# A change to a kernel

A Trainium2 kernel in raw Bass. Each change is traced through the code before it is run; then its result is given, and at the end why.

## The inputs

From the reference program:

~~~python
D_MODEL = 1024
BATCH = 1
SEQ = 256
DEPTH = 2
N_MIXERS = 2
HEAD_DIM = 64
N_HEADS = D_MODEL // HEAD_DIM
N_RWKV = (DEPTH + 1) // 2
N_MOBA = DEPTH // 2
DECAY_LORA = max(32, int(round(1.8 * D_MODEL ** 0.5 / 32)) * 32)
AAA_LORA = max(32, int(round(1.8 * D_MODEL ** 0.5 / 32)) * 32)
GATE_LORA = max(32, int(round(0.6 * D_MODEL ** 0.8 / 32)) * 32)
GN_EPS = HEAD_DIM * 1e-5
MOBA_BLOCK = 256
MOBA_TOPK = 3
Q_CHUNK = 128
ROPE_THETA = 10000.0
D_FF = -(-8 * D_MODEL // (3 * 256)) * 256
ALPHA = (2 * DEPTH) ** 0.25
BETA = (8 * DEPTH) ** -0.25
LN_EPS = 1e-5
DEPTH_2 = 1
N_MEM = 256
CONV_CH = D_MODEL
CONV_WIDTH = 31
N_HEADS_2 = 8
HEAD_DIM_2 = D_MODEL // N_HEADS_2
ATTN_W = N_HEADS_2 * HEAD_DIM_2
IDX_HEADS = 8
IDX_DIM = 64
TOPK_MAX = 256
Q_BLOCK = 128
X_HEADS = 4
X_HEAD_DIM = 128
X_W = X_HEADS * X_HEAD_DIM
D_FF_2 = 4 * D_MODEL
EPS = 1e-6
IN_SIZES = (CONV_CH, CONV_CH, ATTN_W, ATTN_W, ATTN_W, IDX_HEADS * IDX_DIM, IDX_DIM, IDX_HEADS, D_MODEL, D_MODEL)
def setup_inputs(seed=0):
    out = dict(first_inputs(seed))
    for name, value in second_inputs(seed + 1).items():
        if name != "x":
            out[name + "_2"] = value
    return out
def setup_inputs(seed=0):
    import zlib
    import numpy as np
    out = dict(_drawn_inputs(seed))
    spreads = {}
    factors = {'rwkv_w1': 5.401,
     'rwkv_w2': 5.311,
     'rwkv_a0': 4.056,
     'rwkv_k_k': 5.147,
     'rwkv_k_a': 3.688,
     'rwkv_gn_g': 3.933,
     'rwkv_gn_b': 6.626,
     'norm_mix_g_2': 3.373,
     'b_gate_2': 8.0,
     'conv_b_2': 3.853,
     'conv_ln_g_2': 7.099,
     'conv_ln_b_2': 7.965,
     'norm_x_g_2': 8.0,
     'norm_mem_g_2': 8.0,
     'norm_ffn_g_2': 9.617,
     'norm_final_g_2': 8.093}
    for name, (base, spread) in spreads.items():
        noise = np.random.default_rng([zlib.crc32(name.encode()), seed]).standard_normal(out[name].shape)
        drawn = base * np.exp(spread * noise) if base else spread * noise
        out[name] = __import__('jax').numpy.asarray(drawn.astype(out[name].dtype))
    for name, factor in factors.items():
        out[name] = (out[name] * factor).astype(out[name].dtype)
    return out
~~~

## The kernel

This version passes the check below. Parts that the changes do not touch are left out, as marked.

~~~python
from contextlib import ExitStack
import numpy as np
import concourse.bass as bass
from concourse import mybir
F32 = mybir.dt.float32
F32R = mybir.dt.float32r
ALU = mybir.AluOpType
ACT = mybir.ActivationFunctionType
AX = mybir.AxisListType.X
C = 1024
T = 256
KT = 8
# ... lines 13 to 74 left out
NPA = NLOW + 18048
# ... lines 76 to 87 left out
RING = (EARLY + ['wo0', 'wo1', 'wo2', 'wo3', 'mkA'] + ffn_names(0, 11, 'gu') + ['mkB']
        + ['mv0s', 'mv1s', 'ln1', 'mq0', 'mk0s', 'mq1', 'mk1s', 'mq2', 'mk2s', 'mv2s', 'mv3s', 'mq3', 'mk3s',
           'mo0', 'mo1', 'mo2', 'mo3', 'mvA'] + ffn_names(1, 11, 'gu') + ['mvB', 'ln3']
# ... lines 91 to 109 left out
H_AT = {'y': 0, 'ln0': 4, 'ln1': 8, 'mo': 12, 'ln2': 16, 'nmix': 20, 'ao': 24, 'co': 28, 'mx': 32, 'nx': 36, 'xo': 52, 'nffn': 54}
# ... lines 111 to 115 left out
def build(nc, a, out):
    ctx = ExitStack()
    with ctx:
        CB = ctx.enter_context(nc.sbuf_tensor("CB", [128, NCST], F32))
        VB = ctx.enter_context(nc.sbuf_tensor("VB", [128, len(VECS) * 8], F32))
        RG = ctx.enter_context(nc.sbuf_tensor("RG", [128, 5, 2048], F32))
        Hb = ctx.enter_context(nc.sbuf_tensor("Hb", [128, 2048], F32))
        with nc.sbuf_tensor("SL", [128, 2048], F32R) as SL, nc.sbuf_tensor("XH", [128, 2048], F32R) as XH:
            pass
        Sb = ctx.enter_context(nc.sbuf_tensor("Sb", [128, 2048], F32))
        Xb = ctx.enter_context(nc.sbuf_tensor("Xb", [128, 2048], F32))
        KX = ctx.enter_context(nc.sbuf_tensor("KX", [128, 4, 256], F32))
        VX = ctx.enter_context(nc.sbuf_tensor("VX", [128, 2, 512], F32))
        ST = ctx.enter_context(nc.sbuf_tensor("ST", [128, 512], F32))
        HV = ctx.enter_context(nc.sbuf_tensor("HV", [128, 32], F32))
        with nc.sbuf_tensor("PA", [128, NPA], F32) as PA:
            pass
        AHL = ctx.enter_context(nc.sbuf_tensor("AHL", [128, 2, 2048], F32R))
        AH, AL = AHL[:, 0, :], AHL[:, 1, :]
        WW = ctx.enter_context(nc.sbuf_tensor("WW", [128, 2 * NW, 2048], F32R))
        WH = [WW[:, n, :] for n in (2, 0, 4)]
        WL = [WW[:, n, :] for n in (3, 1, 5)]
        with nc.sbuf_tensor("PF", [128, 2048], F32) as PF, nc.sbuf_tensor("HH", [128, 2, 512], F32R) as HH, \
# ... lines 139 to 144 stand in the diff
        def sem(n):
            return ctx.enter_context(nc.semaphore(n))
        s_vo, s_ao, s_go = sem("dve_own"), sem("act_own"), sem("pool_own")
        s_gb = sem("mix_gains_in")
        s_vec0, s_x1 = sem("mu_in"), sem("xT1_in")
        s_vec, s_x, s_mem, s_cst, s_p2, s_xres, s_out = (
            sem(n) for n in ("vec_in", "xT_in", "mem_in", "const_in", "w2a2_in", "x_in", "out_done"))
        s_ring = [sem(f"ring{i}_in") for i in range(5)]
        s_hi, s_lo, s_wdone = sem("w_hi"), sem("w_lo"), sem("w_used")
        s_mix, s_lora, s_low, s_vp, s_vv = (sem(n) for n in ("mixed", "lora_mm", "lora_out", "vproj_mm", "v_out"))
        s_kr, s_dz, s_dt, s_mid, s_ee = (sem(n) for n in ("kr_mm", "decay_mm", "decay_tanh", "decay_mid", "decay_exp"))
        s_kq, s_nm, s_nr, s_rs_, s_gr, s_gk = (sem(n) for n in ("k_sq", "k_norm_mm", "k_norm", "r_out", "r_decayed", "k_decayed"))
        s_ks, s_yp, s_bm, s_bv = (sem(n) for n in ("k_scaled", "rk_out", "bonus_mm", "bonus_out"))
        s_mkv, s_mkvo, s_mt, s_mte = sem("mem_mm"), sem("mem_out"), sem("memT_mm"), sem("memT_out")
        s_at, s_ad, s_fm, s_gt, s_gta, s_gtg = (sem(n) for n in ("form_out", "form_unit", "form_mm", "gate_mm", "gate_out", "gate_pool"))
        s_tu, s_tua, s_iw, s_wt, s_ix, s_xz = (sem(n) for n in ("turn_mm", "turn_out", "inv_w_mm", "inv_w", "inv_xz_mm", "inv_xz"))
        s_rh, s_rr, s_sv, s_sa, s_st, s_ss = (sem(n) for n in ("rhs_mm", "rhs", "solve_mm", "solved", "state_mm", "state"))
        s_ou, s_yy, s_zero = sem("y_mm"), sem("y_out"), sem("zeroed")
        s_g1, s_g2, s_g3, s_g4, s_yn = (sem(n) for n in ("gn_centred", "gn_sq", "gn_var", "gn_std", "y_normed"))
        s_sq, s_rv, s_rsd, s_rr_, s_nv, s_na = (sem(n) for n in ("rms_sq", "rms_var", "rms_std", "rms_rstd", "rms_out0", "rms_out1"))
        s_tr, s_tca, s_tcv, s_th, s_tl = (sem(n) for n in ("chan_mm", "chan_act", "chan_dve", "act_hi", "act_lo"))
# ... lines 166 to 173 left out
        s_rw, s_rc, s_pm, s_rp, s_v2 = (sem(n) for n in ("rope_raw", "rope_cos", "rope_mm", "rope_out", "moba_v"))
        s_sc, s_mx, s_ex, s_pn, s_pt, s_pta, s_pv, s_oa = (sem(n) for n in (
# ... lines 176 to 286 left out
        QQ = take(2048).rearrange("p (k t) -> p k t", k=8)
        KK = take(2048).rearrange("p (k t) -> p k t", k=8)
        V2 = take(2048).rearrange("p (t c) -> p t c", t=2)
        OT = take(2048).rearrange("p (k t) -> p k t", k=8)
        raw = [take(512) for _ in range(2)]
        rc = [take(512) for _ in range(2)]
        TMP = take(3072)
        OTf = OT.rearrange("p k t -> p (k t)")
        cosb = cst('cos').unsqueeze(1).broadcast_to([128, 2, 256])
        sinb = cst('sin').unsqueeze(1).broadcast_to([128, 2, 256])
        take = area(PH, 0)
        UB = take(8 * 286).rearrange("p (k t) -> p k t", k=8)
        CV = take(2048).rearrange("p (k t) -> p k t", k=8)
        Q3 = take(2048).rearrange("p (k t) -> p k t", k=8)
        K3 = take(2048).rearrange("p (k t) -> p k t", k=8)
        V3 = take(2048).rearrange("p (t c) -> p t c", t=2)
        GC = take(2048).rearrange("p (k t) -> p k t", k=8)
        GA = take(2048).rearrange("p (k t) -> p k t", k=8)
        TM3 = take(3072)
        WI = take(16)
        SC = take(384)
        sgb = [TM3[:, i * 512:(i + 1) * 512] for i in range(2)]
        QI = TM3[:, 1024:2048].rearrange("p (k t) -> p k t", k=4)
        KI = TM3[:, 2048:2304]
# ... lines 311 to 317 stand in the diff
        class Att:
            def __init__(self, at, nh, q, k, v, outp, od, scale, causal, tmp, banks, mask):
                self.at, self.nh, self.q, self.k, self.v, self.outp, self.od = at, nh, q, k, v, outp, od
                self.scale, self.causal, self.banks, self.mask = scale, causal, banks, mask
                self.W = 384 if causal else 512
                self.Sm = v3(tmp[:, 0:768], 384) if causal else None
                o = 768 if causal else 0
                self.P = v3(tmp[:, o:o + 3 * self.W], self.W)
                self.PT = v3(tmp[:, 2048:2048 + 2 * self.W], self.W)
                self.sp = [(0, 128), (128, 384)] if causal else [(0, 256), (256, 512)]
                self.blocks = [(0, 0), (128, 128), (256, 256)] if causal else [(0, 0), (128, 256), (256, 128), (384, 384)]
                self.st = ST[:, 64:88].rearrange("p (s n) -> p s n", n=8)
        A1 = Att(0, 16, lambda h: QQ[hp(h), h // 2, :], lambda h: KK[hp(h), h // 2, :], lambda h, s: V2[:, s, h * 64:h * 64 + 64],
                 lambda h: (hp(h), OT[:, h // 2, :], h % 2 == 1), 2, 0.125, True, TMP, (0, 1, 2, 2, 3, 3), cst('cmask'))
        A2 = Att(16, 8, lambda h: Q3[:, h, :], lambda h: K3[:, h, :], lambda h, s: V3[:, s, h * 128:h * 128 + 128],
                 lambda h: (slice(0, 128), Q3[:, h, :], True), 1, 128 ** -0.5, True, TM3, (0, 1, 2, 2, 3, 3), SC)
        XB, XO = (0, 1, 6, 7), (6, 4, 7, 5)
        TURN = {'nx': ((0, 1), (2, 3)), 'nffn': ((2, 3), (6, 4))}
# ... lines 336 to 345 left out
        def sync_program(d):
# ... lines 347 to 411 left out
            for n in range(4):
                piece(f'mo{n}', wcols(a['moba_w_o'], 512 * (n % 2), 512, 4 * (n // 2), 4))
# ... lines 414 to 453 left out
        def mm3(e, o, l, r, start, stop):
            (lh, ll), (rh, rl) = l, r
            e.matmul(o, lh, rh, start=start, stop=False)
            e.matmul(o, lh, rl, start=False, stop=False)
            return e.matmul(o, ll, rh, start=False, stop=stop)
        def act_k(k, two=None):
            h, l = two or (AH, AL)
            return h[:, k * 256:k * 256 + 256], l[:, k * 256:k * 256 + 256]
        def act_kt(k, tt, two=None):
            h, l = two or (AH, AL)
            o = k * 256 + tt * 128
            return h[:, o:o + 128], l[:, o:o + 128]
        def wsl(name, n, k, c0, c1):
            s = W[name] % NW
            return v3(WH[s], n)[:, k, c0:c1], v3(WL[s], n)[:, k, c0:c1]
        def tensor_program(e):
            def split_ready(name):
                e.wait_ge(s_lo, W[name] + 1)
            def chan_piece(name, b, m, ready=None, two=None):
                for k in range(8):
                    if ready is not None and k % 2 == 0:
                        e.wait_ge(s_tl, ready + k // 2 + 1)
                    t = mm3(e, PS[b][:, m * 256:(m + 1) * 256], wsl(name, 256, k, m * 128, m * 128 + 128), act_k(k, two), k == 0, k == 7)
# ... lines 477 to 482 left out
            def chan_two(name, b0, b1, ready):
                split_ready(name)
                for k in range(8):
                    if k % 2 == 0:
                        e.wait_ge(s_tl, ready + k // 2 + 1)
                    for m, b in enumerate((b0, b1)):
                        t = mm3(e, PS[b][:, m * 256:(m + 1) * 256], wsl(name, 256, k, m * 128, m * 128 + 128), act_k(k), k == 0, k == 7)
                t.then_inc(s_wdone, 1)
            def wide_step(name, b, m, k):
                wh, wl = wsl(name, 256, k, m * 128, m * 128 + 128)
                e.matmul(PS[b][:, :].rearrange("p (a t) -> p a t", a=2), wh, AHL[:, :, k * 256:k * 256 + 256], start=k == 0, stop=False)
                return e.matmul(PS[b][:, 256:512], wl, AH[:, k * 256:k * 256 + 256], start=False, stop=k == 7)
            def wide_piece(name, banks, ready=None):
# ... lines 496 to 500 left out
                else:
                    for k in range(8):
                        if k % 2 == 0:
                            e.wait_ge(s_tl, ready + k // 2 + 1)
# ... lines 505 to 507 left out
            def wide_half(name, banks, tt, ready):
                if tt == 0:
                    split_ready(name)
                for k in range(8):
                    e.wait_ge(s_tl, ready + 8 * tt + k + 1)
                    for m, b in enumerate(banks):
                        wh, wl = wsl(name, 256, k, m * 128, m * 128 + 128)
                        e.matmul(PS[b][:, :].rearrange("p (a t) -> p a t", a=2)[:, :, tt * 128:tt * 128 + 128], wh, AHL[:, :, half_k(k, tt)],
                                 start=k == 0, stop=False)
                        t = e.matmul(PS[b][:, 256 + tt * 128:384 + tt * 128], wl, AH[:, half_k(k, tt)], start=False, stop=k == 7)
# ... lines 518 to 525 left out
            def token_piece(name, b, tt, kp, nk=8, ready=None, two=None, ks=range(4)):
                for k in ks:
                    kk_ = 4 * kp + k
                    if ready is not None and kk_ % 2 == 0:
                        e.wait_ge(s_tl, ready + kk_ // 2 + 1)
                    t = mm3(e, PS[b][:, :], act_kt(kk_, tt, two), wsl(name, 512, k, 0, 512), kk_ == 0, kk_ == nk - 1)
# ... lines 532 to 535 left out
                elif kp == nk // 4 - 1:
# ... lines 537 to 582 left out
            def ffn(f, gated, ready, mem_units=8):
                n, at = FFN_N[f], FFN_AT[f]
                for j in range(n + 1):
                    if j < n:
                        for u, un in enumerate('gu' if gated else 'u'):
                            if gated and j:
                                e.wait_ge(s_fa, SUMS_AT[f] + 2 * j - 1 + u)
                            elif j >= 2:
# ... lines 591 to 604 left out
            def down(f, n, j, tt, mem_units):
# ... lines 606 to 610 left out
                for h in range(2):
                    for m in range(2):
                        c0 = m * 256 + tt * 128
                        hh = HH[:, j % 2, c0:c0 + 128], HL[:, j % 2, c0:c0 + 128]
                        t = mm3(e, PS[4 + 2 * tt + h][:, :], hh, wsl(f'f{f}d{j}', 1024, m, h * 512, h * 512 + 512),
# ... lines 616 to 618 left out
                    elif j == n - 1:
                        t.then_inc(s_dn, 1)
            def attention(A, i):
                at = A.at
                if i < A.nh:
                    b = A.banks[i % 2]
                    if i >= 2:
                        if A.mask is not None:
                            e.wait_ge(s_mx, at + i - 1)
                        else:
                            e.wait_ge(s_ex, at + i - 1)
                    for tt in range(2):
                        lo, hi = A.sp[tt]
                        t = e.matmul(PS[b][:, lo:hi], A.q(i)[:, tt * 128:tt * 128 + 128], A.k(i)[:, 0:hi - lo], start=True, stop=True)
                    t.then_inc(s_sc, 1)
                if 2 <= i < A.nh + 2:
                    h = i - 2
                    b = A.banks[2 + h % 2]
                    e.wait_ge(s_pn, at + h + 1)
                    if h >= 1:
                        e.wait_ge(s_pta, at + h)
                    for n, (dst, s0) in enumerate(A.blocks):
                        t = e.transpose(PS[b][:, dst:dst + 128], A.P[:, h % 3, s0:s0 + 128], ident)
                    t.then_inc(s_pt, 1)
                if i >= 3:
                    h = i - 3
                    parts, _, last = A.outp(h)
                    g = h // A.od
                    b = A.banks[4 + g % 2]
                    pt = A.PT[:, h % 2, :]
                    e.wait_ge(s_pta, at + h + 1)
                    if g >= 1:
                        e.wait_ge(s_oa, OUTS[at] + g)
                    e.matmul(PS[b][parts, 0:256], A.v(h, 0), pt[:, 0:256], start=True, stop=False)
                    if A.causal:
                        t = e.matmul(PS[b][parts, 128:256], A.v(h, 1), pt[:, 256:384], start=False, stop=True)
                    else:
                        t = e.matmul(PS[b][parts, 0:256], A.v(h, 1), pt[:, 256:512], start=False, stop=True)
# ... lines 657 to 669 stand in the diff
                    b = A.banks[4 + g % 2]
                    e.wait_ge(s_pta, h + 1)
                    if g >= 1:
                        e.wait_ge(s_oa, g)
                    for s_, lo, hi in ((0, 0, 256), (1, 256, 384)):
                        for u in (h - 1, h):
                            t = e.matmul(PS[b][hp(u), 256 - hi + lo:256], A.v(u, s_), A.PT[:, u % 2, lo:hi], start=s_ == 0, stop=s_ == 1)
                    t.then_inc(s_pv, 2)
                if 2 <= i < A.nh + 2:
                    h = i - 2
                    b = A.banks[2 + h % 2]
                    e.wait_ge(s_pn, h + 1)
                    if h >= 1:
                        e.wait_ge(s_pta, h)
# ... lines 684 to 689 stand in the diff
            e.wait_ge(*landed('lora'))
            for k in range(8):
                for i in range(2):
                    wv = v3(ring('lora')[:, i * 512:(i + 1) * 512], 64)
                    mixed(i, k)
                    t = e.matmul(PS[5 + i][64 * i:64 * i + 64, 0:256], wv[:, k, :], XM[i][:, k, :], start=k == 0, stop=k == 7)
                    if k == 7:
                        t.then_inc(s_lora, 1)
            e.wait_ge(*landed('g1'))
            wv = v3(ring('g1')[:, 0:1280], 160)
            for m, (c0, c1) in enumerate([(0, 128), (128, 160)]):
                for k in range(8):
                    if m == 0:
                        mixed(2, k)
                    t = e.matmul(PS[7 - 4 * m][0:c1 - c0, 0:256], wv[:, k, c0:c1], XM[0][:, k, :], start=k == 0, stop=k == 7)
                t.then_inc(s_lora, 1)
            for h in range(2):
                for kp in range(2):
                    name = f'v{h}{kp}'
                    e.wait_ge(*landed(name))
                    for tt in range(2):
                        for k in range(4):
                            kx = 4 * kp + k
                            if h == 0 and tt == 0:
                                mixed(3, kx)
                            t = e.matmul(PS[(0, 1, 2, 4)[2 * h + tt]][:, :], XM[1][:, kx, tt * 128:tt * 128 + 128],
                                         v3(ring(name), 512)[:, k, :], start=kx == 0, stop=kx == 7)
# ... lines 717 to 793 left out
            for j in range(4):
                for n, (name, i, slot) in enumerate(((f'k{j}', 4, 0), (f'r{j}', 5, 1))):
# ... lines 796 to 798 left out
                    for m in range(2):
# ... lines 800 to 804 left out
                        elif m and j:
# ... lines 806 to 814 left out
                    elif n == 0:
# ... lines 816 to 948 left out
            for half in range(2):
                for l in range(4, 7):
# ... lines 951 to 955 left out
                    elif l < 6:
# ... lines 957 to 1010 left out
            token_piece('wo0', 6, 1, 0)
            split_ready('wo1')
            token_piece('wo1', 5, 0, 0)
            e.wait_ge(s_yy, 8)
            turn_y(1)
            token_piece('wo1', 7, 1, 0)
            split_ready('wo2')
            token_piece('wo2', 4, 0, 1, ready=H_AT['y'])
            split_ready('wo3')
            token_piece('wo3', 5, 0, 1)
            token_piece('wo2', 6, 1, 1)
            token_piece('wo3', 7, 1, 1)
            to_chan('ln0', S1, [0, 1, 2, 3], 0)
            mem_unit(1)
            ffn(0, True, 'ln0', 2)
            to_chan('ln1', S1, [0, 1, 2, 3], 2)
            mem_unit(3)
            def rope_turn(u):
                e.wait_ge(s_rw, u + 1)
# ... lines 1030 to 1036 stand in the diff
            heads = 0
            token(('mv0s', 'mv1s'), (0, 1), ready=H_AT['ln1'])
            e.wait_ge(s_mkvo, 4)
            for j in range(4):
                if j == 3:
                    split_ready('mv2s')
                    step()
                    token_piece('mv2s', 6, 0, 0)
                    step()
                    token_piece('mv2s', 7, 1, 0)
                    split_ready('mv3s')
                    token_piece('mv3s', 6, 0, 1)
                    rope_turn(5)
                    token_piece('mv3s', 7, 1, 1)
                for u, name in ((2 * j, f'mq{j}'), (2 * j + 1, f'mk{j}s')):
                    split_ready(name)
                    stepping = u in (3, 4, 5, 6, 7)
                    if u == 3:
                        e.wait_ge(s_v2, 2)
                    if u == 4:
                        e.wait_ge(s_rp, 1)
                    if u == 6:
                        e.wait_ge(s_v2, 3)
                    if u == 7:
                        e.wait_ge(s_v2, 4)
# ... lines 1062 to 1084 stand in the diff
                    t.then_inc(s_wdone, 1)
                elif kp:
# ... lines 1087 to 1102 stand in the diff
                for tt in range(2):
                    moba_out(n, tt, (0, 1))
                    if (n, tt) != (3, 1):
                        step()
            for tt in range(2):
                for n in range(2, 4):
                    moba_out(n, tt, (2, 3))
            to_chan('ln2', S1, [0, 1, 2, 3], 4)
            mem_unit(5)
            ffn(1, True, 'ln2', 6)
            e.wait_ge(s_ly, 7)
            mem_unit(6)
            mem_unit(7)
            to_chan('nmix', S1, [0, 1, 2, 3])
            for j in range(4):
                if j >= 2:
                    e.wait_ge(s_ub, j - 1)
                if j:
# ... lines 1121 to 1158 left out
            def step2():
                nonlocal heads
                attention(A2, heads)
                heads += 1
            heads = 0
# ... lines 1164 to 1197 left out
            for j in range(4):
# ... lines 1199 to 1206 left out
                chan_piece(f'ao{j}', j % 2, 0, H_AT['ao'] if j == 0 else None, AO)
                chan_piece(f'ao{j}', j % 2, 1, None, AO)
# ... lines 1209 to 1212 left out
            token(('mx0', 'mx1'), (4, 6), ready=H_AT['mx'], two=MX)
            split_ready('mx2')
            token_piece('mx2', 5, 0, 0, two=MX)
            split_ready('mx3')
            token_piece('mx3', 5, 0, 1, two=MX)
            token_piece('mx2', 7, 1, 0, two=MX)
            token_piece('mx3', 7, 1, 1, two=MX, ks=(0, 1))
            turn_half('nx', 0)
            token_piece('mx3', 7, 1, 1, two=MX, ks=(2, 3))
# ... lines 1222 to 1236 left out
            def cross_values(i):
                b, pt = 4 + i % 2, A3.PT[:, i % 2, :]
                e.wait_ge(s_pta, 25 + i)
                if i >= 2:
                    e.wait_ge(s_oa, 15 + i)
# ... lines 1242 to 1261 left out
            e.wait_ge(s_oa, 18)
            for tt in range(2):
                for n in range(2):
                    if tt == 0:
                        split_ready(f'xo{n}')
                    if (tt, n) == (0, 1):
                        e.wait_ge(s_oa, 20)
# ... lines 1269 to 1280 left out
        def scalar_program(s):
            own_act = Own(s, s_ao)
            hi_n = 0
            def ahead(name, n=2):
                nonlocal hi_n
                while hi_n < len(SPLIT) and RING.index(SPLIT[hi_n]) <= RING.index(name) + n:
                    s.wait_ge(*landed(SPLIT[hi_n]))
                    if hi_n >= NW:
                        s.wait_ge(s_wdone, hi_n - NW + 1)
                    s.activation(WH[hi_n % NW], ring(SPLIT[hi_n]), ACT.Copy, bias=0.0, scale=1.0).then_inc(s_hi, 1)
                    hi_n += 1
            def piece_done(name):
                s.wait_ge(s_wdone, W[name] + 1)
            def y_out(part):
# ... lines 1295 to 1298 left out
                for c in (2 * part, 2 * part + 1):
                    s.wait_ge(s_tcv if c % 2 else s_tca, part + 1)
                    sl = slice(c * 512, c * 512 + 512)
                    s.activation(AH[:, sl], Xb[:, sl], ACT.Copy, bias=0.0, scale=1.0).then_inc(s_th, 1)
            def chan_out(name, dst, banks):
                n = CHAN.index(name)
                g_, b_ = GAINS[name]
                for kp in range(5):
# ... lines 1307 to 1316 left out
                    if kp:
# ... lines 1318 to 1320 left out
                        s.activation(AH[:, sl], Xb[:, sl], ACT.Copy, bias=0.0, scale=1.0).then_inc(s_th, 1)
            def half_hi(name, tt, ks):
                n = CHAN.index(name)
                for k in ks:
                    if k < 2:
                        s.wait_ge(s_tr, 4 * n + 2 * tt + k + 1)
                    else:
                        s.wait_ge(s_tl, H_AT[name] + 8 * tt + k - 1)
                    s.activation(AH[:, half_k(k, tt)], turned_k(name, k, tt), ACT.Copy, bias=0.0, scale=vec(GAINS[name][0], k)).then_inc(s_th, 1)
# ... lines 1330 to 1344 left out
            def rounded(src, chunks, scale=1.0, into=AH):
                for c in chunks:
                    sl = slice(c * 512, c * 512 + 512)
                    s.activation(into[:, sl], src[:, sl], ACT.Copy, bias=0.0, scale=scale).then_inc(s_th, 1)
# ... lines 1349 to 1406 left out
            def turned_heads(A, i):
                at = A.at
                if 2 <= i < A.nh + 2:
# ... lines 1410 to 1412 left out
                if i >= 3:
                    h = i - 3
                    _, dst, last = A.outp(h)
                    if last:
                        s.wait_ge(s_pv, at + h + 1)
                        s.activation(dst, PS[A.banks[4 + (h // A.od) % 2]][:, 0:256], ACT.Copy, bias=0.0, scale=1.0).then_inc(s_oa, 1)
            def exped(A, i):
                at = A.at
                if i < A.nh:
# ... lines 1422 to 1429 left out
            def attention(A, i):
                turned_heads(A, i)
                exped(A, i)
# ... lines 1433 to 1507 left out
            def inverted(half, l, g):
# ... lines 1509 to 1512 left out
                elif l == 5:
# ... lines 1514 to 1633 left out
            def rope_raw(u, name):
                piece_done(name)
                if u >= 2:
                    s.wait_ge(s_rp, u - 1)
                s.activation(raw[u % 2], PS[4 + u % 4][:, :], ACT.Copy, bias=0.0, scale=1.0).then_inc(s_rw, 1)
            def moba_v(h, banks, name, half_mm):
                for tt in range(2):
                    s.wait_ge(s_ho, half_mm) if tt == 0 else piece_done(name)
                    s.activation(V2[:, tt, h * 512:h * 512 + 512], PS[banks[tt]][:, :], ACT.Copy, bias=0.0, scale=1.0).then_inc(s_v2, 1)
            ahead('mv0s')
            ahead('mv1s')
            moba_v(0, (0, 1), 'mv1s', 3)
            heads = 0
            for j in range(4):
                if j == 3:
                    ahead('mv2s')
                    attention(A1, heads)
                    attention(A1, heads + 1)
                    heads += 2
                    ahead('mv3s')
# ... lines 1654 to 1668 stand in the diff
                        rope_raw(u, name)
# ... lines 1670 to 1685 stand in the diff
            chan_out('ln2', XT, [0, 1, 2, 3])
            mem_out(5)
            ffn(1, True)
            ahead('ln3', 1)
            layer_norm(3)
            for tt in range(2):
                for h in range(2):
                    s.wait_ge(s_h3v if tt else s_h3g, h + 1)
                    square(tt, h)
                    if (tt, h) == (1, 0):
                        rms_std(1, 0)
            rms_std(1, 1)
            mem_out(6)
            mem_out(7)
            chan_out('nmix', XT, [0, 1, 2, 3])
            def first_taps(j):
                s.wait_ge(s_ub, j + 1)
                for k in (2 * j, 2 * j + 1):
# ... lines 1704 to 1745 left out
            for n, name in enumerate(('vb0', 'vb1')):
                ahead(name)
                attention(A2, n)
            turned_heads(A2, 2)
            dsa_v(1, (6, 7), 'vb1', 8)
            for n in range(8):
# ... lines 1752 to 1754 left out
                if n in (2, 4, 6):
                    s.wait_ge(s_oa, 8 + n)
                    rounded(SQC, (n // 2 - 1,), 1.0, XH)
                ahead(name, 1 if n == 7 else 2)
                exped(A2, 2 + n)
                if n == 7:
                    attention(A2, 10)
                    s.wait_ge(s_oa, 16)
                    rounded(SQC, (3,), 1.0, XH)
# ... lines 1764 to 1771 left out
            s.wait_ge(s_tl, H_AT['ao'] + 4)
# ... lines 1773 to 1782 left out
            for c in range(4):
                s.wait_ge(s_cs, 2 * c + 2)
                rounded(CVf, (c,))
# ... lines 1786 to 1788 left out
            for c in range(4):
# ... lines 1790 to 1792 left out
                rounded(GA.rearrange("p k t -> p (k t)"), (c,), 0.5, XH)
# ... lines 1794 to 1818 left out
            def cross_out(i):
                s.wait_ge(s_pv, 25 + i)
                s.activation(Q3[:, i, :], PS[4 + i % 2][:, 0:256], ACT.Copy, bias=0.0, scale=1.0).then_inc(s_oa, 1)
# ... lines 1822 to 1834 left out
            s.wait_ge(s_oa, 18)
            rounded(Q3.rearrange("p k t -> p (k t)"), (0,))
# ... lines 1837 to 1839 left out
            s.wait_ge(s_oa, 20)
            rounded(Q3.rearrange("p k t -> p (k t)"), (1,))
# ... lines 1842 to 1851 left out
        def vector_program(v):
            own_dve = Own(v, s_vo)
            lo_n = 0
            def ahead(name, n=2):
                nonlocal lo_n
                while lo_n < len(SPLIT) and RING.index(SPLIT[lo_n]) <= RING.index(name) + n:
                    v.wait_ge(s_hi, lo_n + 1)
                    v.tensor_tensor(WL[lo_n % NW], ring(SPLIT[lo_n]), WH[lo_n % NW].bitcast(F32), ALU.subtract).then_inc(s_lo, 1)
                    lo_n += 1
# ... lines 1861 to 1867 left out
            def y_low(part):
                for c in (2 * part, 2 * part + 1):
                    sl = slice(c * 512, c * 512 + 512)
                    v.wait_ge(s_th, H_AT['y'] + c + 1)
                    v.tensor_tensor(AL[:, sl], Xb[:, sl], AH[:, sl].bitcast(F32), ALU.subtract).then_inc(s_tl, 1)
            def chan_out(name, dst, banks):
                n = CHAN.index(name)
                g_, b_ = GAINS[name]
                for kp in range(5):
                    if kp in (1, 3):
                        v.wait_ge(s_tr, 4 * n + kp + 1)
                        for m in range(2):
# ... lines 1880 to 1883 left out
                            elif b_:
# ... lines 1885 to 1888 left out
                    if kp:
# ... lines 1890 to 1892 left out
                        v.tensor_tensor(AL[:, sl], Xb[:, sl], AH[:, sl].bitcast(F32), ALU.subtract).then_inc(s_tl, 1)
            def remainder(name, src, chunks, scale=1.0, two=(AH, AL)):
                for c in chunks:
                    sl = slice(c * 512, c * 512 + 512)
                    v.wait_ge(s_th, H_AT[name] + c + 1)
                    v.scalar_tensor_tensor(out=two[1][:, sl], in0=src[:, sl], scalar=scale, in1=two[0][:, sl].bitcast(F32),
                                           op0=ALU.mult, op1=ALU.subtract).then_inc(s_tl, 1)
# ... lines 1900 to 1922 left out
            def half_low(name, tt, ks):
                for k in ks:
                    v.wait_ge(s_th, H_AT[name] + 8 * tt + k + 1)
                    v.scalar_tensor_tensor(out=AL[:, half_k(k, tt)], in0=turned_k(name, k, tt), scalar=vec(GAINS[name][0], k),
                                           in1=AH[:, half_k(k, tt)].bitcast(F32), op0=ALU.mult, op1=ALU.subtract).then_inc(s_tl, 1)
# ... lines 1928 to 1957 left out
            def ln_second(q):
                v.tensor_scalar(S1[:, 1, 512:1024], S1[:, 1, 512:1024], ST[:, 10:11], ST[:, 3:4], ALU.subtract, ALU.mult).then_inc(s_lx, 1)
# ... lines 1960 to 1990 left out
            def ffn(f, gated):
                n, at = FFN_N[f], FFN_AT[f]
                for j in range(n + 1):
                    if j < n:
# ... lines 1995 to 2007 left out
                        elif gated:
# ... lines 2009 to 2013 left out
                        v.tensor_tensor(HL[:, j % 2, :], HTf[:, j % 2, :], HH[:, j % 2, :].bitcast(F32), ALU.subtract).then_inc(s_fhl, 1)
                    if j >= 1:
                        ahead(f'f{f}d{j - 1}', 1 if j == n else 2)
            def attention(A, i, between=None):
                at = A.at
                if i >= A.nh:
                    return
                st = A.st[:, i % 3, :]
                bank = PS[A.banks[i % 2]]
                v.wait_ge(s_sc, at + i + 1)
                if A.mask is not None:
                    if i >= 2:
                        v.wait_ge(s_ex, at + i - 1)
                    for tt in range(2):
                        lo, hi = A.sp[tt]
                        t = v.tensor_tensor_reduce(A.Sm[:, i % 2, lo:hi], bank[:, lo:hi], A.mask[:, lo:hi], 1.0, TAKEN, ALU.add, ALU.max, st[:, tt:tt + 1])
                else:
                    if i >= 3:
                        v.wait_ge(s_ex, at + i - 2)
                    t = v.tensor_reduce(st[:, 0:2], bank[:, :].rearrange("p (t s) -> p t s", t=2), AX, ALU.max)
                own_dve(t)
                own_dve.done()
                v.tensor_scalar(st[:, 2:4], st[:, 0:2], -A.scale, None, ALU.mult).then_inc(s_mx, 1)
                if between is not None:
                    between()
                v.wait_ge(s_ex, at + i + 1)
                own_dve(v.reciprocal(st[:, 6:8], st[:, 4:6]))
                own_dve.done()
                for tt in range(2):
                    lo, hi = A.sp[tt]
                    t = v.tensor_scalar(A.P[:, i % 3, lo:hi], A.P[:, i % 3, lo:hi], st[:, 6 + tt:7 + tt], None, ALU.mult)
                t.then_inc(s_pn, 1)
# ... lines 2046 to 2066 left out
            def mix(i, n, ks=range(8)):
                for k in ks:
                    if i == 0 and k % 2 == 0:
                        own_dve(v.tensor_tensor(XX[:, k:k + 2, 1:256], XT[:, k:k + 2, 0:255], XT[:, k:k + 2, 1:256], ALU.subtract))
# ... lines 2071 to 2235 left out
            def group_norm(n, c, half, step):
# ... lines 2237 to 2240 left out
                if step == 0:
                    v.wait_ge(s_yy, 4 * half + 2 * c + 2)
                    own_dve(v.tensor_reduce(mu_, Y3, AX, ALU.add))
                if step == 1:
# ... lines 2245 to 2247 left out
                    v.tensor_tensor(Y3, Y3, mu_.unsqueeze(2).broadcast_to([128, 8, 64]), ALU.subtract).then_inc(s_g1, 1)
                if step == 3:
# ... lines 2250 to 2253 left out
                if step == 5:
# ... lines 2255 to 2258 left out
                if step == 6:
# ... lines 2260 to 2262 left out
                if step == 7:
                    own_dve.done()
                    v.tensor_tensor(Y, Y, BV[:, c, half * 512:half * 512 + 512], ALU.add).then_inc(s_yn, 1)
            for half in range(2):
                for l in range(4, 7):
# ... lines 2268 to 2276 left out
                    elif half == 0:
                        block_inverse(1)
                    elif l == 4:
                        for step in (0, 1, 3):
                            group_norm(1, 0, 0, step)
                    elif l == 5:
                        for step in (5, 6, 7):
                            group_norm(1, 0, 0, step)
                        for step in (0, 1):
                            group_norm(2, 1, 0, step)
                    else:
                        ahead('wo0', 0)
                        for step in (3, 5, 6, 7):
                            group_norm(2, 1, 0, step)
# ... lines 2291 to 2300 left out
            for step in range(8):
                group_norm(3, 0, 1, step)
# ... lines 2303 to 2307 left out
            for step in range(2, 8):
                group_norm(4, 1, 1, step)
# ... lines 2310 to 2312 left out
            ahead('wo1')
            ln_token(0, 1, 'wo2', 'wo3')
            chan_out('ln0', XT, [0, 1, 2, 3])
            ffn(0, True)
            v.wait_ge(s_lh, 1)
            ffn_parts(1, 0, 0)
            ahead('mkB', 1)
            ffn_parts(1, 0, 1)
            ln_second(1)
            chan_out('ln1', XT, [0, 1, 2, 3])
            def rope_turned(u):
                d_ = (QQ, KK)[u % 2][:, 2 * (u // 2):2 * (u // 2) + 2, :]
                v.wait_ge(s_pm, u + 1)
                own_dve(v.tensor_tensor(d_, PS[4 + u % 4][:, :].rearrange("p (m t) -> p m t", m=2), sinb, ALU.mult))
                own_dve.done()
                v.wait_ge(s_rc, u + 1)
                v.tensor_tensor(d_, d_, rc[u % 2].rearrange("p (m t) -> p m t", m=2), ALU.add).then_inc(s_rp, 1)
            def moba_remainder(chunks):
# ... lines 2331 to 2337 stand in the diff
            for j in range(4):
                if j == 3:
                    ahead('mv2s')
                    attention(A1, heads)
                    attention(A1, heads + 1)
                    heads += 2
                    ahead('mv3s')
# ... lines 2345 to 2359 stand in the diff
            ahead('mo1')
            moba_remainder((3,))
            ahead('mo2')
            ln_token(2, 5, 'mo2', 'mo3')
            chan_out('ln2', XT, [0, 1, 2, 3])
            ffn(1, True)
            v.wait_ge(s_lh, 3)
            ffn_parts(3, 1, 0)
            ahead('ln3', 1)
            ffn_parts(3, 1, 1)
            v.wait_ge(*landed('ln3'))
            gains = ring('ln3')
            for h in range(2):
                sl = slice(h * 512, h * 512 + 512)
                own_dve(v.scalar_tensor_tensor(out=H[:, 1, sl], in0=S1[:, 1, sl], scalar=ST[:, 10:11], in1=gains[:, sl], op0=ALU.subtract, op1=ALU.mult))
                own_dve.done()
                v.scalar_tensor_tensor(out=H[:, 1, sl], in0=H[:, 1, sl], scalar=ST[:, 3:4], in1=gains[:, 1024 + h * 512:1536 + h * 512],
                                       op0=ALU.mult, op1=ALU.add).then_inc(s_h3v, 1)
# ... lines 2378 to 2381 left out
            def taps(count):
                nonlocal taps_n
                for n in range(taps_n, min(taps_n + count, 240)):
# ... lines 2385 to 2389 left out
                    elif n % 60 >= 2:
# ... lines 2391 to 2394 left out
            def picks(count):
                nonlocal picks_n
                for n in range(picks_n, min(picks_n + count, 35)):
# ... lines 2398 to 2404 left out
                    elif n % 2 == 0:
# ... lines 2406 to 2449 left out
            for n, name in enumerate(('vb0', 'vb1')):
                ahead(name)
                attention(A2, n, lambda: taps(3))
                taps(7)
            for n in range(8):
                ahead(f'gc{n}' if n < 4 else f'ga{n - 4}', 1 if n == 7 else 2)
                attention(A2, 2 + n, lambda: taps(3))
                if n in (2, 4, 6, 7):
                    remainder('ao', SQC, (3 if n == 7 else n // 2 - 1,), 1.0, AO)
# ... lines 2459 to 2467 left out
            v.wait_ge(s_oa, 16)
# ... lines 2469 to 2471 left out
            for c in range(2):
                cv = CV[:, 4 * c:4 * c + 4, :]
                v.tensor_tensor(cv, cv, cmean.unsqueeze(1).broadcast_to([128, 4, 256]), ALU.subtract).then_inc(s_cc, 1)
# ... lines 2475 to 2487 left out
            for j in range(4):
                if j:
                    remainder('mx', GA.rearrange("p k t -> p (k t)"), (j - 1,), 0.5, MX)
# ... lines 2491 to 2497 left out
            remainder('mx', GA.rearrange("p k t -> p (k t)"), (3,), 0.5, MX)
# ... lines 2499 to 2545 left out
        def gpsimd_program(g):
# ... lines 2547 to 2580 left out
            for u in range(8):
                g.wait_ge(s_rw, u + 1)
                if u >= 2:
                    g.wait_ge(s_rp, u - 1)
# ... lines 2585 to 2655 left out
~~~

## The check

Each version is built for the chip and then run in the instruction-level simulator with its race detector on. The run must end, and the outputs must be finite and agree with the reference within bounds. A version can fail by a data race, a semaphore race, a deadlock, NaN or inf, wrong values, a read of memory that it has not written, or a refusal by the build. The simulator fills memory that was never written with NaN and refuses most reads of bytes that still belong to an earlier tile.

## Change 1, to the kernel above

~~~diff
--- before.py
+++ after.py
@@ -139,6 +139,8 @@
                 nc.sbuf_tensor("HL", [128, 2, 512], F32R) as HL:
             pass
         with nc.sbuf_tensor("PK", [128, 6384], F32), nc.sbuf_tensor("KL", [128, 2048], F32R) as KL:
+            pass
+        with nc.sbuf_tensor("PM", [128, 16000], F32), nc.sbuf_tensor("ML", [128, 2048], F32R) as ML:
             pass
         PH = ctx.enter_context(nc.sbuf_tensor("PH", [128, NPA - NLOW], F32))
         PS = [ctx.enter_context(nc.psum_tensor(f"PS{i}", [128, 512], F32)) for i in range(8)]
@@ -311,7 +313,7 @@
         RL = [TM3[:, 2304:2688], TM3[:, 2688:3072]]
         CVf = CV.rearrange("p k t -> p (k t)")
         cmean, crst, SQC = K3[:, 0, :], K3[:, 1, :], Q3.rearrange("p k t -> p (k t)")
-        AO, MX = (XH, SL), (XH, KL)
+        AO, MX, MO = (XH, SL), (XH, KL), (XH, ML)
         sp = [(0, 128), (128, 384)]
         def hp(h):
             return slice(64 * (h % 2), 64 * (h % 2) + 64)
@@ -657,13 +659,15 @@
                     t.then_inc(s_pv, 1)
             def attention_pairs(i):
                 A = A1
-                if i < A.nh and i % 2 == 0:
+                def scores():
                     if i:
                         e.wait_ge(s_mx, i)
                     for lo, hi, t0 in ((0, 128, 0), (128, 384, 128)):
                         for h in (i, i + 1):
                             t = e.matmul(PS[A.banks[h % 2]][:, lo:hi], A.q(h)[:, t0:t0 + 128], A.k(h)[:, 0:hi - lo], start=True, stop=True)
                     t.then_inc(s_sc, 2)
+                if i < 12 and i % 2 == 0:
+                    scores()
                 if i >= 4 and i % 2 == 0:
                     h = i - 3
                     g = h // 2
@@ -684,6 +688,9 @@
                     for dst, s0 in A.blocks:
                         t = e.transpose(PS[b][:, dst:dst + 128], A.P[:, h % 3, s0:s0 + 128], ident)
                     t.then_inc(s_pt, 1)
+                if i in (12, 14):
+                    e.wait_ge(s_rp, 8)
+                    scores()
             def mixed(i, k):
                 if k % 2 == 0:
                     e.wait_ge(s_mix, 2 * (k // 2) + i + 1 if i < 2 else 4 * i + k // 2 + 1)
@@ -1030,7 +1037,7 @@
                 e.matmul(PS[4 + u % 4][:, :], cst('perm'), raw[u % 2], start=True, stop=True).then_inc(s_pm, 1)
             def step():
                 nonlocal heads
-                if heads < 16 and heads % 4 == 0:
+                if heads < 12 and heads % 4 == 0:
                     e.wait_ge(s_rp, heads // 2 + 2)
                 attention_pairs(heads)
                 heads += 1
@@ -1062,23 +1069,22 @@
                     if u >= 4:
                         e.wait_ge(s_rp, u - 3)
                     chan_piece(name, 4 + u % 4, 0)
-                    if stepping and u < 7:
+                    if stepping:
                         step()
+                        if u != 6:
+                            rope_turn(u - 1)
                     chan_piece(name, 4 + u % 4, 1)
                     if stepping:
                         step()
-                    if u == 7:
-                        step()
-                    if u >= 1 and u != 6:
+                    elif u:
                         rope_turn(u - 1)
-            rope_turn(7)
             def moba_out(n, tt, ks=range(4)):
                 kp, h = n // 2, n % 2
                 for k in ks:
                     kx = 4 * kp + k
                     if tt == 0 and h == 0 and k % 2 == 0:
                         e.wait_ge(s_tl, H_AT['mo'] + kx // 2 + 1)
-                    t = mm3(e, PS[4 + 2 * tt + h][:, :], act_kt(kx, tt), wsl(f'mo{n}', 512, k, 0, 512), kx == 0, kx == 7)
+                    t = mm3(e, PS[4 + 2 * tt + h][:, :], act_kt(kx, tt, MO), wsl(f'mo{n}', 512, k, 0, 512), kx == 0, kx == 7)
                 if ks[-1] < 3:
                     return
                 if tt:
@@ -1087,16 +1093,16 @@
                     t.then_inc(s_ho, 1)
             split_ready('mo0')
             e.wait_ge(s_rp, 5)
-            moba_out(0, 0)
-            e.wait_ge(s_rp, 7)
+            moba_out(0, 0, (0, 1))
+            rope_turn(7)
+            moba_out(0, 0, (2, 3))
+            step()
             moba_out(0, 1)
-            e.wait_ge(s_rp, 8)
             step()
             split_ready('mo1')
             moba_out(1, 0)
             step()
             moba_out(1, 1)
-            step()
             step()
             for n in range(2, 4):
                 split_ready(f'mo{n}')
@@ -1654,15 +1660,13 @@
                     moba_v(1, (6, 7), 'mv3s', 4)
                 for u, name in ((2 * j, f'mq{j}'), (2 * j + 1, f'mk{j}s')):
                     ahead(name)
-                    if u == 7:
-                        rope_raw(u, name)
-                        s.wait_ge(s_oa, 2)
-                        rounded(OTf, (0,))
                     if u >= 3:
                         attention(A1, heads)
                         if u == 7:
-                            s.wait_ge(s_oa, 4)
-                            rounded(OTf, (1,))
+                            for c in range(2):
+                                s.wait_ge(s_oa, 2 * c + 2)
+                                rounded(OTf, (c,), 1.0, XH)
+                            rope_raw(u, name)
                         attention(A1, heads + 1)
                         heads += 2
                     if u < 7:
@@ -1670,16 +1674,16 @@
             ahead('mo0')
             for n in range(2):
                 attention(A1, heads + n)
+            ahead('mo1')
             turned_heads(A1, heads + 2)
             s.wait_ge(s_oa, 6)
-            rounded(OTf, (2,))
+            rounded(OTf, (2,), 1.0, XH)
             exped(A1, heads + 2)
             attention(A1, heads + 3)
-            ahead('mo1')
             for n in range(4, 7):
                 attention(A1, heads + n)
             s.wait_ge(s_oa, 8)
-            rounded(OTf, (3,))
+            rounded(OTf, (3,), 1.0, XH)
             ahead('mo2')
             ahead('mvA', 1)
             layer_norm(2)
@@ -2331,7 +2335,7 @@
                 for c in chunks:
                     sl = slice(c * 512, c * 512 + 512)
                     v.wait_ge(s_th, H_AT['mo'] + c + 1)
-                    v.tensor_tensor(AL[:, sl], OTf[:, sl], AH[:, sl].bitcast(F32), ALU.subtract).then_inc(s_tl, 1)
+                    v.tensor_tensor(ML[:, sl], OTf[:, sl], XH[:, sl].bitcast(F32), ALU.subtract).then_inc(s_tl, 1)
             ahead('mv0s')
             ahead('mv1s')
             heads = 0
@@ -2345,15 +2349,16 @@
                     rope_turned(5)
                 for u, name in ((2 * j, f'mq{j}'), (2 * j + 1, f'mk{j}s')):
                     ahead(name)
-                    if u >= 3:
+                    if u == 7:
+                        attention(A1, heads, lambda: rope_turned(6))
+                        attention(A1, heads + 1, lambda: (moba_remainder((0, 1)), rope_turned(7)))
+                        heads += 2
+                    elif u >= 3:
                         attention(A1, heads)
-                        if u == 7:
-                            moba_remainder((0, 1))
-                        attention(A1, heads + 1)
+                        attention(A1, heads + 1, (lambda: rope_turned(u - 1)) if u != 6 else None)
                         heads += 2
-                    if u >= 1 and u != 6:
+                    elif u:
                         rope_turned(u - 1)
-            rope_turned(7)
             ahead('mo0')
             for n in range(4):
                 attention(A1, heads + n, (lambda: moba_remainder((2,))) if n == 2 else None)
~~~

### Trace

1. Hunks in order.
- Allocation: a temporary `PM` (16000 columns) and `ML` (2048) at the base that `PH` then takes.
- `MO = (XH, ML)`.
- `attention_pairs`: scores move to the end of steps 12 and 14, behind `s_rp >= 8`. `step` keeps its own `s_rp` wait only for heads 0, 4, 8.
- Tensor projection loop: `rope_turn(u - 1)` moves between the halves for u = 3, 4, 5, 7, and the step order at u = 7 changes.
- `moba_out` reads `MO`. `moba_out(0, 0)` is split around `rope_turn(7)`, and step 12 comes before `moba_out(0, 1)`.
- Scalar: the rounds go to `XH`, `rope_raw(7)` sits between heads 10 and 11, and `ahead('mo1')` is earlier.
- Vector: the remainder goes to `ML`, and `rope_turned` runs inside `between`.

2. Space. 16000 + 2048 = 18048 columns, which is `NPA - NLOW`, the size of `PH`. The temporary therefore ends where `PH` ends, and the peak does not grow. `ML` is `PH[16000:18048]`.

3. Does `ML` overlap live MoBA data? The printed takes are 4 x 2048 + 2 x 512 + 2 x 512 + 3072 = 13312 columns. From base 0 they end below 16000. The line that sets their base is left out, and so is the home of the memory activations that `mem_unit(5)` to `mem_unit(7)` still need. The printed lines show no overlap; this stays a residual risk.

4. What is `XH`? `SL, XH` are allocated after `Hb` and freed, then `Sb, Xb` take the same sizes, so `XH` is `Xb`. Its earlier contents are the ln1 channel values. They were split into `AH`/`AL` before the projections, and the vector engine issued its part of those reads before the `s_mx` counts that scalar has seen by u = 7. The next printed writer is `chan_out('ln2', XT, ...)`, which waits on `s_tr` turns that tensor issues after its last `moba_out`. MATMULs complete in program order, so those reads are over.

5. Could `layer_norm(2)` scribble on `Xb` while `moba_out(n, 1)` still reads `XH`? Its body and `square` are left out. The low half goes to `ML` rather than `SL`, which keeps it clear of `Sb`, where `S1` appears to live. Nothing printed writes `Xb` there.

6. Tensor step count. u = 3 makes steps 0, 1; u = 4 makes 2, 3; u = 5 makes 4, 5; j == 3 adds 6, 7; u = 6 makes 8, 9; u = 7 makes 10, 11. After that come 12 (before `moba_out(0, 1)`), 13, 14, 15, and the n = 2, 3 loop gives 16, 17, 18. Every pair step up to 18 is present.

7. Turn order. u = 1, 2 take turns 0, 1 through `elif u`; u = 3, 4, 5 take 2, 3, 4; `rope_turn(5)` is explicit; u = 6 has none; u = 7 takes 6; then 7. The vector order is the same: 0, 1, 2, 3, 4, 5, 6, 7. `s_pm` and `s_rp` keep their meaning. The lambda over `u` is called inside the same trip, so it sees the right value.

8. First moved trip, u = 3. Tensor writes half 0 in bank 7, then step 0 scores, then `rope_turn(2)` waits `s_rw >= 3`. Scalar issued `rope_raw(2)` at the end of u = 2, so this is met. Vector head 1 increments `s_mx` to 2, then `between` waits `s_pm >= 3`, issued before half 1. Scalar `rope_raw(3)` needs `s_rp >= 2`, made at u = 2. No cycle.

9. Middle trip, u = 5. Step 4 waits `s_rp >= 4`. `rope_turned(3)` runs within head 3, whose scores came in step 2 and whose turn preceded half 1 of u = 4. Head 2 before it needs `s_ex >= 3`; scalar gets there with `s_pt >= 1` from step 2. Then `rope_turn(4)` needs `rope_raw(4)`, behind head 3's exp and transpose h = 1 from step 3. All are already issued.

10. u = 7. Step 10 waits `s_mx >= 10` and writes scores 10, 11, using channel slot 5, covered by the earlier `s_rp >= 6`. `rope_turn(6)` waits `s_rw >= 7`, after scalar head 9, whose transpose h = 7 is in step 9. Scalar head 10 takes PV of head 7 and raises `s_oa` to 4, so both `s.wait_ge(s_oa, 2 * c + 2)` pass. `s_th` reaches 13 and 14. `rope_raw(7)` waits for `mk3s`, finished by half 1, and `s_rp >= 6`.

11. Can vector head 11 lock with tensor? Its `between` takes `s_th >= 13, 14`, giving `s_tl` 13 and 14, and then wants `s_pm >= 8`. Tensor runs step 11 (`s_pn >= 10`, from head 9), then `moba_out(0, 0, (0, 1))` with `s_tl >= 13`, then `rope_turn(7)` with `s_rw >= 8`. Each wait is on something issued earlier. `split_ready('mo0')` is met because `ahead('mk3s')` already reaches `mo0` and `mo1`; `mo1` needs only `mq3` used. The reverse order in `between` would have locked, but the remainder comes first.

12. Step 12. PV for heads 8, 9 needs `s_pta >= 10` from scalar head 11; transpose h = 10 needs `s_pn >= 11`. Then `s_rp >= 8` needs `rope_turned(7)`, whose turn is issued, and gpsimd's cosine part, which by its waits needs `s_rw >= 8` and `s_rp >= 6`. `s_mx >= 12` was raised before `between`. Scores 12, 13 then follow in banks 0 and 1, already read. Vector head 12 follows.

13. Step 14 needs `s_pta >= 12`, `s_oa >= 5`, `s_pn >= 13`, then `s_mx >= 14`. Scalar head 12 raises `s_oa` to 5 and head 13 gives `s_pta` 12. Between them and `turned_heads(14)` stands `ahead('mo1')`, splitting `mo3` once `mo0` is used. `moba_out(0, 1)` precedes step 13, so that arrives. `turned_heads(14)` gets `s_pv >= 12` and `s_pt >= 13` from step 14, then chunk 2 gives `s_th` 15 for the remainder inside head 14.

14. PSUM. The removed `s_rp >= 7` guarded bank 6 for `moba_out(0, 1)`; step 12's `s_rp >= 8` now stands before it. Bank 4 is guarded by `s_rp >= 5`, and banks 5 and 7 by the 8. The group open in bank 4 is interrupted only by bank 7 and attention banks 0 to 3. The Trainium skill's PSUM page limits `first_mm` clearing to one bank, so the partial sum survives. The split call returns early at `ks[-1] < 3`, and only (2, 3) reaches the increment code.

15. `raw` and `rc` reuse. `rope_raw(u)` waits `s_rp >= u - 1`, covering turn and cosine reads of u - 2. gpsimd has the same wait. In vector `between`, `own_dve.done()` orders the two writes of `d_`.

16. Operands: every `mo` chunk 0 to 3 is written to `XH` by scalar and to `ML` by vector before its `s_tl`. Both are F32R tiles in SBUF, read through `bitcast(F32)` on vector. No reader of the old `AH`/`AL` pair is left for `mo`.

17. Weighing. No cycle, count error or unguarded bank was found. The riskiest new access is the `ML` write in the `PH` tail, with `XH` over `Xb` next; `v.wait_ge(s_th, H_AT['mo'] + c + 1)` and the tensor `s_tl` wait close their ordering, while occupancy rests on partly unseen layout. The forecast is a pass.

Verdict before the run: it passes the check (chance of passing: 79 in 100).

### Result

The version passed the check. It also gave the right result on a Trainium2 chip.

## Why change 1 passed

A near version failed with a data race:

~~~text
RaceCondition: Single-core race (core 0)
WRITE(AHL) without proper synchronization with prior op READ(AHL) which is PE instruction #2803, but this WRITE is only synchronized with PE instructions through #2799.
Prior Instruction I-7918 :  PE Matmult out=[dt.float32@PS7_set+256:[[512, 128], [1, 256]]] in=[dt.float32r@AHL_set:[[4096, 128], [1, 256]], dt.float32r@WW_set+6272:[[12288, 128], [1, 128]]] start_tensor_calc=False stop_tensor_calc=False tile_size=(128, 128) tile_position=(0, 0) 
[cut]
~~~

From that version to this one:

~~~diff
--- before.py
+++ after.py
@@ -140,4 +140,6 @@
             pass
         with nc.sbuf_tensor("PK", [128, 6384], F32), nc.sbuf_tensor("KL", [128, 2048], F32R) as KL:
+            pass
+        with nc.sbuf_tensor("PM", [128, 16000], F32), nc.sbuf_tensor("ML", [128, 2048], F32R) as ML:
             pass
         PH = ctx.enter_context(nc.sbuf_tensor("PH", [128, NPA - NLOW], F32))
@@ -312,5 +314,5 @@
         CVf = CV.rearrange("p k t -> p (k t)")
         cmean, crst, SQC = K3[:, 0, :], K3[:, 1, :], Q3.rearrange("p k t -> p (k t)")
-        AO, MX = (XH, SL), (XH, KL)
+        AO, MX, MO = (XH, SL), (XH, KL), (XH, ML)
         sp = [(0, 128), (128, 384)]
         def hp(h):
@@ -1083,5 +1085,5 @@
                     if tt == 0 and h == 0 and k % 2 == 0:
                         e.wait_ge(s_tl, H_AT['mo'] + kx // 2 + 1)
-                    t = mm3(e, PS[4 + 2 * tt + h][:, :], act_kt(kx, tt), wsl(f'mo{n}', 512, k, 0, 512), kx == 0, kx == 7)
+                    t = mm3(e, PS[4 + 2 * tt + h][:, :], act_kt(kx, tt, MO), wsl(f'mo{n}', 512, k, 0, 512), kx == 0, kx == 7)
                 if ks[-1] < 3:
                     return
@@ -1664,5 +1666,5 @@
                             for c in range(2):
                                 s.wait_ge(s_oa, 2 * c + 2)
-                                rounded(OTf, (c,))
+                                rounded(OTf, (c,), 1.0, XH)
                             rope_raw(u, name)
                         attention(A1, heads + 1)
@@ -1676,5 +1678,5 @@
             turned_heads(A1, heads + 2)
             s.wait_ge(s_oa, 6)
-            rounded(OTf, (2,))
+            rounded(OTf, (2,), 1.0, XH)
             exped(A1, heads + 2)
             attention(A1, heads + 3)
@@ -1682,5 +1684,5 @@
                 attention(A1, heads + n)
             s.wait_ge(s_oa, 8)
-            rounded(OTf, (3,))
+            rounded(OTf, (3,), 1.0, XH)
             ahead('mo2')
             ahead('mvA', 1)
@@ -2334,5 +2336,5 @@
                     sl = slice(c * 512, c * 512 + 512)
                     v.wait_ge(s_th, H_AT['mo'] + c + 1)
-                    v.tensor_tensor(AL[:, sl], OTf[:, sl], AH[:, sl].bitcast(F32), ALU.subtract).then_inc(s_tl, 1)
+                    v.tensor_tensor(ML[:, sl], OTf[:, sl], XH[:, sl].bitcast(F32), ALU.subtract).then_inc(s_tl, 1)
             ahead('mv0s')
             ahead('mv1s')
~~~

The easiest place to break is u = 7 on scalar. The passing kernel ran `rope_raw(u, name)` before the rounds, and its `piece_done(name)` waits until `mk3s` is used, so no projection matmul still read `AH`. This change puts `rope_raw(u, name)` after both rounds. The rounds now wait only on `s_oa` and on what scalar met in head 10, while tensor may still be in `chan_piece(name, 4 + u % 4, 1)`, which reads `AH` and `AL`.

The near version wrote `rounded(OTf, (c,))` into `AH` there. Its message names a read of `AHL` at `PS7_set+256`: bank 7, second half, first 256 `AH` columns. With u = 7 giving bank 7, it is likely the k = 0 matmul of `mk3s`. The write is not printed; likely it is chunk 0, columns 0 to 511.

What prevents it is `rounded(OTf, (c,), 1.0, XH)`, with `ML` for the remainder and `act_kt(kx, tt, MO)` for the readers. No projection reads those buffers. `ML` takes columns 16000 to 18047 of `PH`, past the 13312 MoBA columns if these start at 0. The rule, that an overwrite must be ordered after earlier reads on another engine, comes from the message.

The trace in hindsight. The forecast was right, but the deciding hazard was only half met. Step 10 noted that `rope_raw(7)` "waits for `mk3s`" and comes after the rounds, yet never asked who still reads `AH` then. Step 4 shows `XH` free and step 16 shows the new pair used throughout, which does close the risk to `AH`; whether `ML` is free stayed the residual risk of step 3.

Step 14 is false: "interrupted only by bank 7 and attention banks 0 to 3". The bank 4 group stays open until `mo2`, so `moba_out(0, 1)` in bank 6 and `moba_out(1, 0)` in bank 5 also come between. The conclusion holds, since each is another bank. Step 16 is also wrong in a detail: the vector engine reads only `XH` through `bitcast(F32)` and writes `ML`, which nothing there reads back. Nothing rests on it.

Steps 3 and 5 rested on left-out lines: the area base, the memory activations' home, `layer_norm(2)` and `square`. The passing run settles those for the simulator, and the chip result was right too.

To carry over. When a change moves a buffer write ahead of the wait that marked its last readers done, list the matmuls on the other engine that may still read the old buffer, and check that the write goes to bytes none of them reads.
